# Start of the attention pipeline: the waits in front of the second unit's scores and the gate filler given to the first unit

A Trainium2 kernel in raw Bass, reviewed for correctness before it was run.

## The reference

~~~python
import math, functools
import jax, jax.numpy as jnp
from jax import lax
import numpy as np
D_MODEL = 1024
BATCH = 1
SEQ = 512
DEPTH = 1
HEAD_DIM = 64
N_META = 16
BLOCK_Q = 128
PAD = BLOCK_Q - N_META
SEG_BLOCKS = 8
SUB = 64
RWKV_HEADS = 6
SB_HEADS = 5
FOX_HEADS = 5
RWKV_W = RWKV_HEADS * HEAD_DIM
SB_W = SB_HEADS * HEAD_DIM
FOX_W = FOX_HEADS * HEAD_DIM
DECAY_RANK = 64
ICLR_RANK = 64
N_BRANCH = 3
SHIFT_W = 3 * RWKV_W + DECAY_RANK + ICLR_RANK
REST_W = 3 * SB_W + 3 * FOX_W + FOX_HEADS + N_BRANCH * D_MODEL
D_IN = SHIFT_W + REST_W
N_GROUPS = 4
EXPERTS_PER_GROUP = 4
N_EXPERTS = N_GROUPS * EXPERTS_PER_GROUP
TOP_K = 2
D_EXPERT = 256
NORM_EPS = 1e-6
RWKV_LN_EPS = 64e-5
NEG_INF = -1e30
kernel_name = "hybrid_rwkv7_stickbreak_fox_hiermoe"
def rms_norm(x, g, eps=NORM_EPS):
    xf = x.astype(jnp.float32)
    y = xf * lax.rsqrt(jnp.mean(xf * xf, axis=-1, keepdims=True) + eps)
    return (y * g.astype(jnp.float32)).astype(x.dtype)
def token_shift(u, mu):
    prev = jnp.pad(u, ((0, 0), (1, 0), (0, 0)))[:, :-1]
    return u + (prev - u) * mu
def rwkv7_time_mix(r, k, v, wd, ad, w_up, w0, a_up, a0, k_k, k_a, r_k, ln_g, ln_b):
    dt = r.dtype
    f32 = jnp.float32
    B, L, _ = r.shape
    logw = -jax.nn.softplus(-(w0 + jnp.tanh(wd) @ w_up).astype(f32)) - 0.5
    decay = jnp.exp(-jnp.exp(logw))
    a = jax.nn.sigmoid((a0 + ad @ a_up).astype(f32))
    hs = lambda u: u.astype(f32).reshape(B, L, RWKV_HEADS, HEAD_DIM)
    r, k, v, decay, a = hs(r), hs(k), hs(v), hs(decay), hs(a)
    kk = k * k_k.astype(f32)
    kk = kk / jnp.maximum(jnp.sqrt(jnp.sum(kk * kk, axis=-1, keepdims=True)), 1e-12)
    k = k * (1.0 + (a - 1.0) * k_a.astype(f32))
    def step(S, inp):
        r_t, w_t, k_t, v_t, kk_t, a_t = inp
        sa = jnp.einsum('bhvk,bhk->bhv', S, -kk_t)
        S = (S * w_t[:, :, None, :]
             + sa[..., None] * (kk_t * a_t)[:, :, None, :]
             + v_t[..., None] * k_t[:, :, None, :])
        return S, jnp.einsum('bhvk,bhk->bhv', S, r_t)
    xs = (jnp.moveaxis(r, 1, 0), jnp.moveaxis(decay, 1, 0), jnp.moveaxis(k, 1, 0),
          jnp.moveaxis(v, 1, 0), jnp.moveaxis(kk, 1, 0), jnp.moveaxis(a, 1, 0))
    S0 = jnp.zeros((B, RWKV_HEADS, HEAD_DIM, HEAD_DIM), f32)
    _, y = lax.scan(step, S0, xs)
    y = jnp.moveaxis(y, 0, 1)
    mean = jnp.mean(y, axis=-1, keepdims=True)
    var = jnp.mean(jnp.square(y - mean), axis=-1, keepdims=True)
    y = (y - mean) * lax.rsqrt(var + RWKV_LN_EPS)
    y = y.reshape(B, L, RWKV_W) * ln_g.astype(f32) + ln_b.astype(f32)
    bonus = jnp.sum(r * k * r_k.astype(f32), axis=-1, keepdims=True) * v
    return (y + bonus.reshape(B, L, RWKV_W)).astype(dt)
def to_padded_heads(u, n_heads):
    B, L, _ = u.shape
    u = u.reshape(B, L, n_heads, HEAD_DIM).transpose(0, 2, 1, 3)
    return jnp.pad(u, ((0, 0), (0, 0), (PAD, 0), (0, 0)))
def from_padded_heads(o):
    B, H, T, d = o.shape
    return o[:, :, PAD:].transpose(0, 2, 1, 3).reshape(B, T - PAD, H * d)
def causal_sweep(block_fn, n_blocks):
    outs = []
    for b0 in range(0, n_blocks, SEG_BLOCKS):
        b1 = min(b0 + SEG_BLOCKS, n_blocks)
        outs.append(lax.map(functools.partial(block_fn, key_len=b1 * BLOCK_Q), jnp.arange(b0, b1)))
    return jnp.concatenate(outs, axis=0)
def stick_breaking_attention(q, k, v):
    B, H, T, d = q.shape
    scale = 1.0 / math.sqrt(d)
    f32 = jnp.float32
    def block(i, key_len):
        nsub = key_len // SUB
        kb, vb = k[:, :, :key_len], v[:, :, :key_len]
        q0 = i * BLOCK_Q
        qb = lax.dynamic_slice_in_dim(q, q0, BLOCK_Q, axis=2)
        z = jnp.einsum('bhqd,bhkd->bhqk', qb, kb, preferred_element_type=f32) * scale
        key_pos = jnp.arange(key_len)
        qpos = q0 + jnp.arange(BLOCK_Q)
        mask = (key_pos[None, :] < qpos[:, None]) & (key_pos[None, :] >= PAD)
        log_1mb = jnp.where(mask, jax.nn.log_sigmoid(-z), 0.0)
        lr = log_1mb.reshape(B, H, BLOCK_Q, nsub, SUB)
        j_in = jnp.arange(SUB)
        upper_in = (j_in[:, None] > j_in[None, :]).astype(f32)
        tail_in = jnp.einsum('bhqnj,js->bhqns', lr, upper_in)
        m_blk = jnp.arange(nsub)
        upper_blk = (m_blk[:, None] > m_blk[None, :]).astype(f32)
        later = jnp.einsum('bhqm,mn->bhqn', jnp.sum(lr, axis=-1), upper_blk)
        tail = (tail_in + later[..., None]).reshape(B, H, BLOCK_Q, key_len)
        A = jnp.where(mask, jnp.exp(jax.nn.log_sigmoid(z) + tail), 0.0)
        return jnp.einsum('bhqk,bhkd->bhqd', A.astype(v.dtype), vb)
    out = causal_sweep(block, T // BLOCK_Q)
    return out.transpose(1, 2, 0, 3, 4).reshape(B, H, T, d)
def forgetting_attention(q, k, v, logf_cum):
    B, H, T, d = q.shape
    scale = 1.0 / math.sqrt(d)
    def block(i, key_len):
        kb, vb, fk = k[:, :, :key_len], v[:, :, :key_len], logf_cum[:, :, :key_len]
        q0 = i * BLOCK_Q
        qb = lax.dynamic_slice_in_dim(q, q0, BLOCK_Q, axis=2)
        fq = lax.dynamic_slice_in_dim(logf_cum, q0, BLOCK_Q, axis=2)
        s = jnp.einsum('bhqd,bhkd->bhqk', qb, kb, preferred_element_type=jnp.float32) * scale
        s = s + fq[..., :, None] - fk[:, :, None, :]
        key_pos = jnp.arange(key_len)
        qpos = q0 + jnp.arange(BLOCK_Q)
        mask = (key_pos[None, :] <= qpos[:, None]) & (key_pos[None, :] >= PAD)
        p = jax.nn.softmax(jnp.where(mask, s, NEG_INF), axis=-1)
        return jnp.einsum('bhqk,bhkd->bhqd', p.astype(v.dtype), vb)
    out = causal_sweep(block, T // BLOCK_Q)
    return out.transpose(1, 2, 0, 3, 4).reshape(B, H, T, d)
def hybrid_mixer(n, w_in, rwkv_mu, rwkv_w_up, rwkv_w0, rwkv_a_up, rwkv_a0, rwkv_k_k, rwkv_k_a,
                 rwkv_r_k, rwkv_ln_g, rwkv_ln_b, fox_f_b, fox_q_g, fox_k_g,
                 w_p_rwkv, w_p_sb, w_p_fox, w_out):
    B, L, D = n.shape
    u = n @ w_in
    u_shift = token_shift(u[..., :SHIFT_W], rwkv_mu)
    u_rest = u[..., SHIFT_W:]
    r, k, v, wd, ad = jnp.split(
        u_shift, [RWKV_W, 2 * RWKV_W, 3 * RWKV_W, 3 * RWKV_W + DECAY_RANK], axis=-1)
    sbq, sbk, sbv, fq, fk, fv, f_logit, gates = jnp.split(
        u_rest, [SB_W, 2 * SB_W, 3 * SB_W, 3 * SB_W + FOX_W, 3 * SB_W + 2 * FOX_W,
                 3 * SB_W + 3 * FOX_W, 3 * SB_W + 3 * FOX_W + FOX_HEADS], axis=-1)
    y_a = rwkv7_time_mix(r, k, v, wd, ad, rwkv_w_up, rwkv_w0, rwkv_a_up, rwkv_a0,
                         rwkv_k_k, rwkv_k_a, rwkv_r_k, rwkv_ln_g, rwkv_ln_b)
    y_b = from_padded_heads(stick_breaking_attention(
        to_padded_heads(sbq, SB_HEADS), to_padded_heads(sbk, SB_HEADS), to_padded_heads(sbv, SB_HEADS)))
    fq = rms_norm(fq.reshape(B, L, FOX_HEADS, HEAD_DIM), fox_q_g).reshape(B, L, FOX_W)
    fk = rms_norm(fk.reshape(B, L, FOX_HEADS, HEAD_DIM), fox_k_g).reshape(B, L, FOX_W)
    logf = jax.nn.log_sigmoid((f_logit + fox_f_b).astype(jnp.float32))
    logf = jnp.pad(logf, ((0, 0), (PAD, 0), (0, 0)))
    logf_cum = jnp.cumsum(logf, axis=1).transpose(0, 2, 1)
    y_c = from_padded_heads(forgetting_attention(
        to_padded_heads(fq, FOX_HEADS), to_padded_heads(fk, FOX_HEADS),
        to_padded_heads(fv, FOX_HEADS), logf_cum))
    g = jax.nn.sigmoid(gates).reshape(B, L, N_BRANCH, D)
    merged = (g[:, :, 0] * (y_a @ w_p_rwkv)
              + g[:, :, 1] * (y_b @ w_p_sb)
              + g[:, :, 2] * (y_c @ w_p_fox))
    return merged @ w_out
def hierarchical_moe(n, wg, bg, we, be, w_gate, w_up, w_down):
    B, L, D = n.shape
    t = n.reshape(B * L, D)
    N = t.shape[0]
    lg = (t @ wg + bg).astype(jnp.float32)
    pg = jax.nn.softmax(lg, axis=-1)
    g_idx = jnp.argmax(lg, axis=-1)
    p_group = jnp.take_along_axis(pg, g_idx[:, None], axis=-1)
    le = (t @ we + be).astype(jnp.float32).reshape(N, N_GROUPS, EXPERTS_PER_GROUP)
    le_sel = jnp.take_along_axis(le, g_idx[:, None, None], axis=1)[:, 0]
    top_v, top_i = lax.top_k(le_sel, TOP_K)
    p_top = jax.nn.softmax(top_v, axis=-1)
    expert_id = g_idx[:, None] * EXPERTS_PER_GROUP + top_i
    combine = jnp.sum(jax.nn.one_hot(expert_id, N_EXPERTS, dtype=jnp.float32)
                      * (p_group * p_top)[..., None], axis=1).astype(t.dtype)
    y = jnp.zeros_like(t)
    for e in range(N_EXPERTS):
        he = jax.nn.silu(t @ w_gate[e]) * (t @ w_up[e])
        y = y + combine[:, e:e + 1] * (he @ w_down[e])
    return y.reshape(B, L, D)
def setup_inputs(seed: int = 0) -> dict:
    key = jax.random.key(seed)
    ks = jax.random.split(key, 32)
    f32 = jnp.float32
    nrm = lambda k, shape, s: jax.random.normal(k, shape, f32) * s
    unif = lambda k, shape, lo, hi: jax.random.uniform(k, shape, f32, lo, hi)
    return {
        "x": nrm(ks[0], (BATCH, SEQ, D_MODEL), 1.0),
        "meta_tokens": nrm(ks[1], (N_META, D_MODEL), 1.0),
        "norm1_g": 1.0 + nrm(ks[2], (DEPTH, D_MODEL), 0.02),
        "w_in": nrm(ks[3], (DEPTH, D_MODEL, D_IN), D_MODEL ** -0.5),
        "rwkv_mu": unif(ks[4], (DEPTH, SHIFT_W), 0.0, 1.0),
        "rwkv_w_up": nrm(ks[5], (DEPTH, DECAY_RANK, RWKV_W), 0.1),
        "rwkv_w0": unif(ks[6], (DEPTH, RWKV_W), -6.0, 1.0),
        "rwkv_a_up": nrm(ks[7], (DEPTH, ICLR_RANK, RWKV_W), 0.1),
        "rwkv_a0": nrm(ks[8], (DEPTH, RWKV_W), 0.5),
        "rwkv_k_k": 0.85 + nrm(ks[9], (DEPTH, RWKV_HEADS, HEAD_DIM), 0.05),
        "rwkv_k_a": 1.0 + nrm(ks[10], (DEPTH, RWKV_HEADS, HEAD_DIM), 0.05),
        "rwkv_r_k": nrm(ks[11], (DEPTH, RWKV_HEADS, HEAD_DIM), 0.1),
        "rwkv_ln_g": 1.0 + nrm(ks[12], (DEPTH, RWKV_W), 0.02),
        "rwkv_ln_b": nrm(ks[13], (DEPTH, RWKV_W), 0.02),
        "fox_f_b": unif(ks[14], (DEPTH, FOX_HEADS), 2.0, 6.0),
        "fox_q_g": 1.0 + nrm(ks[15], (DEPTH, HEAD_DIM), 0.02),
        "fox_k_g": 1.0 + nrm(ks[16], (DEPTH, HEAD_DIM), 0.02),
        "w_p_rwkv": nrm(ks[17], (DEPTH, RWKV_W, D_MODEL), RWKV_W ** -0.5),
        "w_p_sb": nrm(ks[18], (DEPTH, SB_W, D_MODEL), SB_W ** -0.5),
        "w_p_fox": nrm(ks[19], (DEPTH, FOX_W, D_MODEL), FOX_W ** -0.5),
        "w_out": nrm(ks[20], (DEPTH, D_MODEL, D_MODEL), D_MODEL ** -0.5),
        "norm2_g": 1.0 + nrm(ks[21], (DEPTH, D_MODEL), 0.02),
        "moe_wg": nrm(ks[22], (DEPTH, D_MODEL, N_GROUPS), D_MODEL ** -0.5),
        "moe_bg": nrm(ks[23], (DEPTH, N_GROUPS), 0.01),
        "moe_we": nrm(ks[24], (DEPTH, D_MODEL, N_EXPERTS), D_MODEL ** -0.5),
        "moe_be": nrm(ks[25], (DEPTH, N_EXPERTS), 0.01),
        "moe_w_gate": nrm(ks[26], (DEPTH, N_EXPERTS, D_MODEL, D_EXPERT), D_MODEL ** -0.5),
        "moe_w_up": nrm(ks[27], (DEPTH, N_EXPERTS, D_MODEL, D_EXPERT), D_MODEL ** -0.5),
        "moe_w_down": nrm(ks[28], (DEPTH, N_EXPERTS, D_EXPERT, D_MODEL), D_EXPERT ** -0.5),
    }
def reference(x, meta_tokens, norm1_g, w_in, rwkv_mu, rwkv_w_up, rwkv_w0, rwkv_a_up, rwkv_a0,
              rwkv_k_k, rwkv_k_a, rwkv_r_k, rwkv_ln_g, rwkv_ln_b, fox_f_b, fox_q_g, fox_k_g,
              w_p_rwkv, w_p_sb, w_p_fox, w_out, norm2_g, moe_wg, moe_bg, moe_we, moe_be,
              moe_w_gate, moe_w_up, moe_w_down):
    B = x.shape[0]
    meta = jnp.broadcast_to(meta_tokens[None].astype(x.dtype), (B, N_META, D_MODEL))
    h = jnp.concatenate([meta, x], axis=1)
    for l in range(DEPTH):
        h = h + hybrid_mixer(rms_norm(h, norm1_g[l]), w_in[l], rwkv_mu[l], rwkv_w_up[l],
                             rwkv_w0[l], rwkv_a_up[l], rwkv_a0[l], rwkv_k_k[l], rwkv_k_a[l],
                             rwkv_r_k[l], rwkv_ln_g[l], rwkv_ln_b[l], fox_f_b[l], fox_q_g[l],
                             fox_k_g[l], w_p_rwkv[l], w_p_sb[l], w_p_fox[l], w_out[l])
        h = h + hierarchical_moe(rms_norm(h, norm2_g[l]), moe_wg[l], moe_bg[l], moe_we[l],
                                 moe_be[l], moe_w_gate[l], moe_w_up[l], moe_w_down[l])
    return h[:, N_META:]
_drawn_inputs = setup_inputs
def setup_inputs(seed=0):
    import zlib
    import numpy as np
    out = dict(_drawn_inputs(seed))
    spreads = {}
    factors = {'rwkv_ln_g': 11.899,
     'rwkv_ln_b': 5.44,
     'fox_q_g': 8.0,
     'fox_k_g': 7.53,
     'moe_bg': 32.246,
     'moe_be': 23.641,
     'norm2_g': 4.523}
    for name, (base, spread) in spreads.items():
        noise = np.random.default_rng([zlib.crc32(name.encode()), seed]).standard_normal(out[name].shape)
        drawn = base * np.exp(spread * noise) if base else spread * noise
        out[name] = __import__('jax').numpy.asarray(drawn.astype(out[name].dtype))
    for name, factor in factors.items():
        out[name] = (out[name] * factor).astype(out[name].dtype)
    return out
~~~

## The kernel before

This version passed the check below.

Parts that the change does not touch are left out, as marked.

~~~python
from contextlib import ExitStack
import concourse.bass as bass
from concourse import mybir
F32 = mybir.dt.float32
U32 = mybir.dt.uint32
I32 = mybir.dt.int32
ALU = mybir.AluOpType
ACT = mybir.ActivationFunctionType
AX = mybir.AxisListType.X
P = 128
D = 1024
DC = D // P
META = 16
SEQ = 512
L = META + SEQ
HALF = L // 2
NT = SEQ // P
HD = 64
RH, SH, FH = 6, 5, 5
RW, SW, FW = RH * HD, SH * HD, FH * HD
RC = RW // P
SHIFT_W = 3 * RW + 2 * HD
SC = SHIFT_W // P
C_SBQ = SHIFT_W
C_SBK = C_SBQ + SW
C_SBV = C_SBK + SW
C_FQ = C_SBV + SW
C_FK = C_FQ + FW
C_FV = C_FK + FW
C_F = C_FV + FW
C_G = C_F + FH
PIECE = 256
RING = 3
WARM = (27, 3, 9)
RING_W = FW + FH
CH = 64
NCH = SEQ // CH
LP = NCH * CH
DECAY_W = META + 1 + NCH * (CH + 1)
POOL_BUFS = 4 * 3 + 4
NG, EPG = 4, 4
NE = NG * EPG
DE = 256
EPS = 1e-6
LN_EPS = 64e-5
DECAY = 0.6065306597126334
NEG = -1e30
EARLY_GATES = 5
EARLY_SLOTS = 3
SHIFT_ORDER = (4, 1, 2, 0, 3)
PARAMS_A, PARAMS_B = 16 * 8, 16 * 16
META_FILL = (("gram", 3), ("H1", 1), ("G1", 2), ("H2", 1), ("G2", 2), ("H3", 1), ("G3", 2), ("U", 2), ("S", 0))
TURN_FILL = 5
LEVEL_FILL = 3
W_FILL = 4
AFFINE_FILL = 3
NORM_AT = ((1, 3), (1, 4), (1, 5), (2, 1), (2, 2), (2, 3))
CAP = 96
NR = NE * CAP // P
T_SPLIT = 4
NOV = SEQ * 2 // (CAP + 1)
N_SUM = NR - 3
MAIN = [EPG * (r % 3) + r // 3 for r in range(NR)]
SHARED = [EPG * 3 + q for q in range(EPG)]
LOADS = [x for q in range(EPG) for x in ((MAIN[3 * q], 3 * q), (SHARED[q], 3 * q + 2), (MAIN[3 * q + 1], 3 * q + 1), (MAIN[3 * q + 2], 3 * q + 2))]
SLOTS = 5
def weight_slots():
    free_after = [-1] * SLOTS
    plan = []
    for e, last in LOADS:
        s = min(range(SLOTS), key=lambda z: (free_after[z], z))
        plan.append((e, s, free_after[s] + 1))
        free_after[s] = last
    return plan
PLAN = weight_slots()
SLOT_OF = {e: s for e, s, _ in PLAN}
TURN_OF = {e: 1 + sum(z == s for _, z, _ in PLAN[:i]) for i, (e, s, _) in enumerate(PLAN)}
SLOT0_LOADS = sum(s == 0 for _, s, _ in PLAN)
KT = [(META + P * i, P) for i in range(NT)] + [(0, META)]
F_AT = 5 * 512 - META
SB, FOX = "sb", "fox"
GROUPS = [((SB, 0), (SB, 1)), ((SB, 2), (SB, 3)), ((SB, 4), (FOX, 4)), ((FOX, 0), (FOX, 1)), ((FOX, 2), (FOX, 3))]
SB_UNITS, FOX_FIRST = 3 * NT, 2 * NT
FOX_N = [META + P * (i + 1) for i in range(NT)]
FOX_AT = [sum(FOX_N[:i]) for i in range(NT + 1)]
UNIT_FILL = ((4, 2), (5, 2), (6, 2), (7, 2))
UNITS = [(g, i) for g in range(len(GROUPS)) for i in range(NT)]
NU = len(UNITS)
heads_of = lambda u, kind: [(j, hh) for j, (k_, hh) in enumerate(GROUPS[UNITS[u][0]]) if k_ == kind]
GATES_H = 8
GATES_LO = 10
def hybrid_layer(nc, x, meta, g1, w_in, mu, w_up, w0, a_up, a0, k_k, k_a, r_k, ln_g, ln_b, f_b, q_g, k_g,
                 wp_r, wp_s, wp_f, w_out, g2, wg, bg, we, be, m_gate, m_up, m_down, out):
    n2_dram = nc.dram_tensor("n2_rows", [SEQ, D], F32, kind="Internal").ap()
    f_dram = nc.dram_tensor("forget_rows", [FH, L], F32, kind="Internal").ap()
    with ExitStack() as ctx:
        def sb(name, shape, dt=F32):
            return ctx.enter_context(nc.sbuf_tensor(name, shape, dt))
        sems = {}
        def sem(name):
            if name not in sems:
                sems[name] = ctx.enter_context(nc.semaphore(name))
            return sems[name]
        ctx.enter_context(nc.allow_non_contiguous_dma("small parameter vectors"))
        ps = ctx.enter_context(nc.psum_tensor("ps", [P, 8, 512], F32))
        psf = ps[:].rearrange("p b n -> p (b n)")
        ident = sb("ident", [P, P])
        ones = sb("ones", [P, P])
        head_ones = sb("head_ones", [P, P])
        tri_lt = sb("tri_lt", [P, P])
        ident2 = sb("ident2", [P, CH])
        centre2 = sb("centre2", [P, CH])
        strict_st = sb("strict_st", [P, CH])
        incl_st = sb("incl_st", [P, CH])
        lev_ts = sb("lev_ts", [P, 6, CH], U32)
        lev_st = sb("lev_st", [P, 6, CH], U32)
        reset = sb("reset", [P, L])
        chan = sb("chan", [P, 64])
        g1c, muc, w0c, a0c = chan[:, 0:8], chan[:, 8:18], chan[:, 18:21], chan[:, 21:24]
        kkc, kac, rkc = chan[:, 24:27], chan[:, 27:30], chan[:, 30:33]
        lgc, lbc = chan[:, 33:36], chan[:, 36:39]
        qgc, kgc, qg8 = chan[:, 39:40], chan[:, 40:41], chan[:, 41:42]
        g2c, eps_c, g2p = chan[:, 42:50], chan[:, 50:51], chan[:, 51:59]
        up_w = sb("up_w", [P, RW])
        fb = sb("fb", [P, FH])
        rbias = sb("rbias", [P, NG + NE])
        rw_pad = sb("rw", [P, DC, 32])
        rw = rw_pad[:, :, 0:NG + NE]
        iota_f = sb("iota_f", [P, P])
        iota_row = sb("iota_row", [P, NE])
        fall_row = sb("fall_row", [P, NE])
        choice_id = sb("choice_id", [P, 2 * NT])
        dump_id = sb("dump_id", [P, 1])
        stat2 = sb("stat2", [P, 4 * NT])
        stat = sb("stat", [P, 16])
        lgT = sb("lgT", [P, P])
        f_min = sb("f_min", [P, 4])
        f_sum = sb("f_sum", [P, 4])
        f_inv = sb("f_inv", [P, 2])
        h = sb("h", [P, NT, D])
        yT_all = sb("yT_all", [P, 9, SEQ])
        yT = [yT_all[:, 3 * i:3 * i + 3, :] for i in range(3)]
        ARENA = 41100
        arena = sb("arena", [P, ARENA])
        at = [0]
        def carve(shape, dt=F32, start=None):
            if start is not None:
                at[0] = start
            n = 1
            for s in shape:
                n *= s
            v = arena[:, at[0]:at[0] + n]
            at[0] += n
            assert at[0] <= ARENA, at[0]
            if len(shape) == 2:
                v = v.rearrange("p (a b) -> p a b", a=shape[0])
# ... lines 157 to 159 left out
        U = carve([SC, L + 1])
        QK = carve([10, L])
        QKV_flat = arena[:, SC * (L + 1):]
        V = carve([5, 2 * SW])
# ... lines 164 to 203 left out
        early_w = yT_all[:, 3:9, :].rearrange("p a n -> p (a n)").rearrange("p (s c n) -> p s c n", s=EARLY_SLOTS, c=DC)
        weights_of_gate = lambda n: early_w[:, n % EARLY_SLOTS, :, :] if n < EARLY_GATES else gate_w[:, (n + 1) % 4, :, :]
        gates_hi = carve([3 * DC - GATES_H - GATES_LO, SEQ])
        gates_lo = carve([GATES_LO, SEQ], start=0)
# ... lines 208 to 265 left out
        N_SHIFT = SC // 2
        N_HOME = N_SHIFT + 5
        LATE_IN = 16
# ... lines 269 to 282 left out
        NF = len(groups)
        STEPS = NF * DC
# ... lines 285 to 293 left out
        HEAD_FILL = STEPS - sum(n_ for _, n_ in pe_order[:last_fill])
# ... lines 295 to 298 left out
        group_bank = lambda f: (0 if f < 2 else 2) + f % 2
        gate_bank = lambda n: (2 if n < EARLY_GATES else 6) + n % 2
        out_bank = lambda t, k: (2 if t == 0 else 4) + k
        def qchunk(kind, i, part):
# ... lines 303 to 305 left out
        def scores_of(u, j0, nh):
            n = FOX_N[UNITS[u][1]]
            stride = 512 if n <= 512 else n
            o = 1536 * (u % 2) + stride * j0
            return psf[:, o:o + nh * stride].rearrange("p (j n) -> p j n", j=nh)[:, :, 0:n]
        def weights_of(u, j0, nh):
            return p_f[:, u % 2, j0:j0 + nh, 0:FOX_N[UNITS[u][1]]]
        block = ctx.enter_context(nc.Block())
        def follow(eng, chain):
# ... lines 315 to 321 left out
        def _(sp):
# ... lines 323 to 332 left out
            load_piece(0)
            par = sem("params_in")
            for dst, src in ((muc, mu.rearrange("(c p) -> p c", p=P)),
                             (w0c, w0.rearrange("(c p) -> p c", p=P)), (a0c, a0.rearrange("(c p) -> p c", p=P)),
# ... lines 337 to 339 left out
                             (rkc, r_k.rearrange("(c h) d -> (h d) c", h=2))):
                sp.dma_start(dst, src).then_inc(par, 16)
            for i in range(1, RING):
                load_piece(i)
            par = sem("g1_in")
            sp.wait_ge(par, 16)
            sp.wait_ge(sem("rw_clear"), 1)
            swapped = lambda z, i: z.rearrange("(c h p) -> h p c", h=2, p=HD)[1 - i]
            for dst, src in ((lgc[0:64], swapped(ln_g, 0)), (lgc[64:128], swapped(ln_g, 1)), (lbc[0:64], swapped(ln_b, 0)), (lbc[64:128], swapped(ln_b, 1)),
# ... lines 349 to 355 left out
                             (rw[:, :, NG:], we.rearrange("(c p) n -> p c n", p=P))):
                sp.dma_start(dst, src).then_inc(par, 16)
            for i in range(RING, len(pieces)):
                if i < N_SHIFT + 3:
# ... lines 360 to 367 left out
            def gate_weights(n):
                if EARLY_SLOTS <= n < EARLY_GATES:
                    sp.wait_ge(sem("gate_psum"), n - EARLY_SLOTS + 1)
                if n >= EARLY_GATES:
                    sp.wait_ge(sem("gate_psum"), n - 3)
                c0 = C_G + (n % 3) * D + (n // 3) * P
                sp.dma_start(weights_of_gate(n), wv[:, :, c0:c0 + P]).then_inc(sem(f"tile_in{n % 4}"), 16)
            sp.wait_ge(sem("fill_psum"), 1 + last_group(N_SHIFT + 2))
            for n in range(EARLY_GATES):
                gate_weights(n)
            sp.wait_ge(sem("dve_phase"), 2)
            sp.wait_ge(sem("act_phase"), 2)
            sp.wait_ge(sem("ln_psum"), RC)
            for n in range(EARLY_GATES, 3 * DC):
                gate_weights(n)
            sp.wait_ge(sem("dve_phase"), 3)
# ... lines 384 to 461 left out
        def _(pool):
# ... lines 463 to 529 left out
            for u in range(SB_UNITS):
                pool.wait_ge(sem("A_exp"), u + 1)
                nh = len(heads_of(u, SB))
                a = p_f[:, u % 2, 0:nh, FOX_N[UNITS[u][1]] - P - META:FOX_N[UNITS[u][1]]]
                done(g.affine_select(out=a, in_=a, pattern=[[0, nh], [-1, P + META]], compare_op=ALU.is_gt, fill=0.0, base=META,
                                     channel_multiplier=1), "A_ready")
                if u < 3:
                    fox_query_scale((0, 1, 4)[u])
                if u == 2:
                    pool.wait_ge(sem("fcum_ready"), 1)
                    g.dma_start(f_dram[:, :], fcum[0:FH, :]).then_inc(sem("f_rows"), 16)
                if u == 3:
# ... lines 542 to 604 left out
        def _(act):
# ... lines 606 to 766 left out
            def softplus_part(u):
# ... lines 768 to 771 left out
                if u >= 2:
                    act.wait_ge(sem("sp_ready"), u - 1)
                e = s_e[:, u % 2, 0:len(hs), 0:FOX_N[UNITS[u][1]]]
                done(a.activation(e, scores_of(u, 0, len(hs)), ACT.Abs))
                done(a.activation(e, e, ACT.Exp, scale=-1.0))
                done(a.activation(e, e, ACT.Ln, bias=1.0), "l_ready")
            def weights(u):
# ... lines 779 to 785 left out
                for j, _ in fx:
                    c = 2 * (u % 2) + j
                    z = p_f[:, u % 2, j, 0:FOX_N[UNITS[u][1]]]
                    ins = a.activation(z, z, ACT.Exp, scale=-1.0, bias=f_min[:, c:c + 1], accum_out=f_sum[:, c:c + 1])
                    done(ins, "p_ready" if j == fx[-1][0] else "act_chain")
            softplus_part(0)
            weights(0)
            softplus_part(1)
            for u, (gi, i) in enumerate(UNITS):
                b0, cols = 3 * (u % 2), slice(i * P, (i + 1) * P)
                act.wait_ge(sem("pT_psum"), u + 1)
                if u >= 2:
                    act.wait_ge(sem("of_psum"), u - 1)
                a.activation(pT[:, u % 2, 1, 0:i + 1, :], ps[:, b0 + 1, 0:(i + 1) * P].rearrange("p (k n) -> p k n", n=P), ACT.Copy).then_inc(sem("pTs_ready"), 1)
                act.wait_ge(sem("of_psum"), u + 1)
                if gi == 2:
                    done(a.activation(yT[1][0:64, 2, cols], ps[0:64, b0 + 2, 256:256 + P], ACT.Copy))
                    done(a.activation(yT[2][64:128, 2, cols], ps[64:128, b0 + 2, 256:256 + P], ACT.Copy), "of_used")
                else:
                    done(a.activation(yT[1][:, gi, cols] if gi < 2 else yT[2][:, gi - 3, cols], ps[:, b0 + 2, 256:256 + P], ACT.Copy), "of_used")
                if u + 1 < NU:
                    weights(u + 1)
# ... lines 808 to 810 left out
            for n in range(3 * DC):
                act.wait_ge(sem("gate_out"), n + 1)
                done(a.activation(gate(n), gate(n), ACT.Sigmoid), "gate_ready")
            done(a.activation(stat[:, 8:9], stat[:, 0:1], ACT.Copy), "act_phase")
# ... lines 815 to 869 left out
        def _(dve):
# ... lines 871 to 902 left out
            AL, BL, KL = (z[:, :, 0:L] for z in (At, Bt, Kt))
# ... lines 904 to 959 left out
            def gate_logits(n):
                dve.wait_ge(sem("gate_psum"), n + 1)
                done(v.tensor_copy(gate(n), ps[:, gate_bank(n), :]), "gate_out")
            dve.wait_ge(sem("g1_in"), PARAMS_B)
            done(tt(rw, rw, g2c.rearrange("p (c a) -> p c a", a=1).broadcast_to([P, DC, NG + NE]), ALU.mult))
# ... lines 965 to 1013 left out
                        gate_logits(0)
            for p in range(RC):
                dve.wait_ge(sem("y_psum"), p + 1)
                done(tt(yT[0][:, p, :], ps[:, 5 + p, :], Y0s[p].rearrange("p n t -> p (n t)"), ALU.add), "y_out_rwkv")
            dve.wait_ge(sem("fill_out"), NF)
            done(tt(flog[:, 0:4, :], flog[:, 0:4, :], fb[:].rearrange("p (a n) -> p a n", a=1).broadcast_to([P, 4, FH]), ALU.add))
            done(tt(flog[0:16, 4, :], flog[0:16, 4, :], fb[0:16, :], ALU.add), "f_pre")
            dve.wait_ge(sem("act_phase"), 2)
            gate_logits(1)
            for c in range(RC + 1):
                if c < RC:
                    dve.wait_ge(sem("ln_psum"), c + 1)
                    done(ts(Kt[:, c, 0:SEQ], ps[:, 6 + c % 2, :], 1.0 / HD, LN_EPS, ALU.mult, ALU.add), "var_ready")
                if c >= 1:
                    var, y_ = Kt[:, c - 1, 0:SEQ], yT[0][:, c - 1, :]
                    dve.wait_ge(sem("rs_ready"), RC + 6 + c)
                    done(tt(y_, y_, var, ALU.mult))
                    done(ts(y_, y_, lgc[:, c - 1:c], lbc[:, c - 1:c], ALU.mult, ALU.add))
                    done(tt(y_, y_, tc_[:, c - 1, META:], ALU.add))
                    if c < RC:
                        gate_logits(c + 1)
            done(v.memset(stat[:, 13:14], 0.0), "dve_phase")
            dve.wait_ge(sem("fcum_psum"), 1)
            done(v.tensor_tensor_scan(fcum[0:FH, :], ones[0:FH, 0:1].broadcast_to([FH, L]), psf[0:FH, F_AT:F_AT + L], 0.0, ALU.mult, ALU.add), "fcum_ready")
            for n in range(RC + 1, EARLY_GATES):
                gate_logits(n)
            dve.wait_ge(sem("ln_psum"), RC)
            dve.wait_ge(sem("fnorm_done"), 6)
            gates_out, steps = EARLY_GATES, 0
            def gates_until(steps):
                nonlocal gates_out
                while gates_out < min(3 * DC, EARLY_GATES + steps // DC):
                    gate_logits(gates_out)
                    gates_out += 1
            def later_keys(u):
                hs, n = heads_of(u, SB), FOX_N[UNITS[u][1]]
                dve.wait_ge(sem("l_ready"), u + 1)
                if u >= 2:
                    dve.wait_ge(sem("pT_psum"), u - 1)
                z, w = scores_of(u, 0, len(hs)), weights_of(u, 0, len(hs))
                done(stt(w, z, 0.0, s_e[:, u % 2, 0:len(hs), 0:n], ALU.max, ALU.add), "sp_ready")
                for j, _ in hs:
                    back = p_f[:, u % 2, j, 0:n][:, ::-1]
                    done(v.tensor_tensor_scan(back, reset[:, L - n:L][:, ::-1], back, 0.0, ALU.mult, ALU.add))
                done(tt(w, z, w, ALU.subtract), "r_ready")
            def biased(u):
                fx, i = heads_of(u, FOX), UNITS[u][1]
                n = FOX_N[i]
                dve.wait_ge(sem("s_ready"), u + 1)
                dve.wait_ge(sem("pT_psum"), u - 1)
                for j, hh in fx:
                    c = 2 * (u % 2) + j
                    ins = v.tensor_tensor_reduce(p_f[:, u % 2, j, 0:n], scores_of(u, j, 1)[:, 0, :], fbias[:, hh, FOX_AT[i]:FOX_AT[i + 1]], -1.0, -NEG, ALU.add, ALU.min,
                                                 f_min[:, c:c + 1])
                    done(ins, "m_ready" if j == fx[-1][0] else "dve_chain")
            def normalised(u):
                fx = heads_of(u, FOX)
                j0, nh, n = fx[0][0], len(fx), FOX_N[UNITS[u][1]]
                dve.wait_ge(sem("p_ready"), u - FOX_FIRST + 1)
                c = 2 * (u % 2) + j0
                done(v.reciprocal(f_inv[:, 0:nh], f_sum[:, c:c + nh]))
                z = weights_of(u, j0, nh)
                done(tt(z, z, f_inv[:, 0:nh].rearrange("p (j a) -> p j a", a=1).broadcast_to([P, nh, n]), ALU.mult), "pn_ready")
            dve.wait_ge(sem("consts_ready"), 3)
            done(v.memset(pT_meta, 0.0))
            later_keys(0)
            for u, (gi, i) in enumerate(UNITS):
                par, b0, nk, fill_ = u % 2, 3 * (u % 2), i + 1, UNIT_FILL[i]
                dve.wait_ge(sem("pT_psum"), u + 1)
                if u >= 2:
                    dve.wait_ge(sem("of_psum"), u - 1)
                done(v.tensor_copy(pT[:, par, 0, 0:nk, :], ps[:, b0, 0:nk * P].rearrange("p (k n) -> p k n", n=P)))
                v.tensor_copy(pT_meta[0:META, par, :, :], ps[0:META, b0 + 2, 0:2 * P].rearrange("p (j n) -> p j n", j=2)).then_inc(sem("pTs_ready"), 1)
                gates_until(steps + fill_[0])
                steps += sum(fill_)
                if u + 1 == FOX_FIRST:
                    dve.wait_ge(sem("consts_ready"), NT + 3)
                if u + 1 < NU:
                    if u + 1 < SB_UNITS:
                        later_keys(u + 1)
                    if u + 1 >= FOX_FIRST:
                        biased(u + 1)
                    if u + 2 == SB_UNITS:
                        done(v.memset(stat[:, 13:14], 0.0), "dve_phase")
                    gates_until(steps)
                    if u + 1 >= FOX_FIRST:
                        normalised(u + 1)
            done(v.memset(stat[:, 13:14], 0.0), "dve_phase")
            for n in range(gates_out, 3 * DC):
                gate_logits(n)
            dve.wait_ge(sem("of_psum"), NU)
            n = 0
            for dc in range(DC):
                for b in range(3):
                    dve.wait_ge(sem("gate_ready"), n + 1)
                    dve.wait_ge(sem("proj_psum"), n + 1)
                    dst = merged[:, dc, :] if b == 0 else macc[:]
                    done(tt(dst, gate(n), ps[:, (0, 1, 2, 3, 4, 5)[n % 6], :], ALU.mult), "proj_used")
                    if b > 0:
                        done(tt(merged[:, dc, :], merged[:, dc, :], macc[:], ALU.add), *(["merged_ready"] if b == 2 else []))
                    n += 1
            def residual(t, k):
                dve.wait_ge(sem("wo_psum"), 2 * t + k + 1)
                if k == 0:
                    dve.wait_ge(sem(f"tile_in{t}"), 16 * (2 + 3 * DC // 4))
                cols = slice(512 * k, 512 * k + 512)
                done(tt(h[:, t, cols], h[:, t, cols], ps[:, out_bank(t, k), :], ALU.add), "wo_used")
            def high_chunks_T(t):
                dve.wait_ge(sem("n2T_psum"), 2 * t + 2)
                done(v.tensor_copy(n2T[:, 4:8, t * P:(t + 1) * P], ps[:, 6 * (t % 2) + 1, :].rearrange("p (c n) -> p c n", c=4)), "n2T_high")
            for t in range(NT):
                residual(t, 0)
                if t >= 1:
                    high_chunks_T(t - 1)
                if t == NT - 1:
                    dve.wait_ge(sem("lgT_psum"), 1)
                    done(v.tensor_copy(lgT[0:32 * (NT - 1), :], ps[0:32 * (NT - 1), 3, 0:P]), "lgT_ready")
                residual(t, 1)
            high_chunks_T(NT - 1)
            NGE = NG + NE
            R = lambda i, w=NE: rt[:, i, 0:NT * w].rearrange("p (t e) -> p t e", t=NT)
            row3 = lambda z, w: z.rearrange("p (t a) -> p t a", a=1).broadcast_to([P, z.shape[-1], w])
            rep = lambda z, w, n=NT: z.rearrange("p (a e) -> p a e", a=1).broadcast_to([P, n, w])
            dve.wait_ge(sem("rstd2_ready"), NT)
            dve.wait_ge(sem("lg_psum"), 1)
            lg_ps = ps[:, 2, 0:NT * 32].rearrange("p (t e) -> p t e", t=NT)[:, :, 0:NGE]
            done(tt(lgx, lg_ps, row3(stat2[:, 2 * NT:3 * NT], NGE), ALU.mult))
            done(tt(lgx, lgx, rep(rbias[:], NGE), ALU.add))
            lg, le = lgx[:, :, 0:NG], lgx[:, :, NG:]
            oh1, oh2 = oh12[:, 0:NT, :], oh12[:, NT:, :]
            def first(onehot, vals, mx, w, tmp):
                done(tt(onehot, vals, row3(mx, w), ALU.is_equal))
                done(tt(onehot, onehot, rep(fall_row[:, 0:w], w), ALU.mult))
                done(v.tensor_reduce(tmp, onehot, AX, ALU.max))
                done(tt(onehot, onehot, row3(tmp, w), ALU.is_equal))
# ... lines 1149 to 1284 left out
        def _(pe):
# ... lines 1286 to 1394 left out
            def gate_products():
                for n in range(3 * DC):
                    pe.wait_ge(sem(f"tile_in{n % 4}"), 16 * (n // 4 + 2))
                    if n >= 2:
                        pe.wait_ge(sem("gate_out"), n - 1)
                    for c in range(DC):
                        ins = mm(ps[:, gate_bank(n), :], weights_of_gate(n)[:, c, :], nT[:, c, META:L], start=(c == 0), stop=(c == DC - 1))
# ... lines 1402 to 1483 left out
                if p == 0:
                    pe.wait_ge(sem("T_ready"), 4)
                side_by_side((7, cm(At), cm(Bt), 0, 0), (0, cm(Bt), cm(At), 0, 1)).then_inc(sem("n_psum"), 1)
                if p >= 1:
                    pe.wait_ge(sem("affine_ready"), 3 * p)
                    pe.wait_ge(sem("y0_ready"), p)
                side_by_side((4, cm(Bt), cm(At), 0, 0), (6, cm(At), idq, 0, 1)).then_inc(sem("nt_psum"), 1)
                fill_qkv(TURN_FILL)
                extra = ((cm(Kt), cm(At)), (vsrc, lambda r, c: centre2[r, :]), (cm(Kt), cm(Rt)), (cm(Kt), idq), (cm(Bt), cm(Rt)))
                for lv in range(1, 6):
                    if lv >= 2:
                        pe.wait_ge(sem("x_out"), 3 + 6 * p + lv - 1)
                    pe.wait_ge(sem("T_ready"), 4 + 6 * p + lv)
                    side_by_side((5, um(NTm), um(Tm), 0, 1), (7, *extra[lv - 1], 0, 0)).then_inc(sem("H_psum"), 1)
                    if (p, lv) in NORM_AT:
                        norm_sums(NORM_AT.index((p, lv)))
                    else:
                        fill_qkv(2)
                    if lv == 1:
                        pe.wait_ge(sem("at_ready"), p + 1)
                    pe.wait_ge(sem("H_ready"), 3 + 5 * p + lv)
                    if lv < 5:
                        side_by_side((6, um(TTm), um(Hm), 1, 0), (4, um(Hm), um(TTm), 1, 1)).then_inc(sem("G_psum"), 1)
                    else:
                        side_by_side((6, um(AKT), um(VT), 0, 1), (4, um(Hm), um(TTm), 1, 1)).then_inc(sem("G_psum"), 1)
                    if (p, lv) == (RC - 1, 5):
                        pe.wait_ge(sem("fill_out"), NF)
                        fill(LEVEL_FILL)
                    fill_qkv(LEVEL_FILL)
                pe.wait_ge(sem("T_ready"), 4 + 6 * p + 6)
                pe.wait_ge(sem("x_out"), 3 + 6 * p + 5)
                side_by_side((5, um(TTm), um(AtT), 1, 0), (7, cm(Bt), idq, 0, 0)).then_inc(sem("w1_psum"), 1)
                pe.wait_ge(sem("akv_ready"), p + 2)
                if p >= 1:
                    pe.wait_ge(sem("fms_ready"), 3 * p)
                side_by_side((0, um(TTm), um(Hm), 1, 0), (1, um(KtT), um(VT), 0, 0, "first")).then_inc(sem("w2_psum"), 1)
                more = fill if p == RC - 1 else fill_qkv
                more(W_FILL)
                pe.wait_ge(sem("w1_ready"), p + 1)
                pe.wait_ge(sem("w2_ready"), p + 2)
                pe.wait_ge(sem("x_out"), 3 + 6 * p + 6)
                side_by_side((4, um(W1), um(BtT), 0, 0), (6, um(VT), um(RKT), 0, 1, "first"))
                side_by_side((5, um(W1), um(RBT), 0, 0), (6, um(W2), um(RBT), 0, 1, "then")).then_inc(sem("q_psum"), 1)
                side_by_side((1, um(BtT), um(W2), 0, 0, "then")).then_inc(sem("d_psum"), 1)
                more(AFFINE_FILL)
            pe.wait_ge(sem("affine_ready"), 3 * RC)
            pe.wait_ge(sem("y0_ready"), RC)
            for c in range(NCH):
                for p in range(RC):
                    if c >= 1:
                        pe.wait_ge(sem("S_ready"), 1 + RC * (c - 1) + p + 1)
                    state = S0[:, p, :] if c == 0 else Ss[p][:, c - 1, :]
                    if c < NCH - 1:
                        for q in range(2):
                            ins = mm(ps[half(q), (0, 1, 4)[p], 0:CH], body(Bt, p)[half(q), c, :], state[half(q), :], start=True, stop=True)
                        ins.then_inc(sem("s_psum"), 1)
                    for q in range(2):
                        ins = mm(ps[half(1 - q), 5 + p, c * CH:(c + 1) * CH], state[half(q), :], body(Rt, p)[half(q), c, :], start=True, stop=True)
                    if c == NCH - 1:
                        ins.then_inc(sem("y_psum"), 1)
                fill(1)
            def scores(u):
                gi, i = UNITS[u]
                grp, n = GROUPS[gi], FOX_N[i]
                stride = 512 if n <= 512 else n
                qs = slice(META + i * P, META + (i + 1) * P)
                if u == 1:
                    pe.wait_ge(sem("gate_out"), EARLY_GATES)
                    pe.wait_ge(sem("fcum_ready"), 1)
                for j, k0, k1 in [(0, 512, n), (0, 0, 512), (1, 0, n - 32), (1, n - 32, n)] if n > 512 else [(0, 0, n), (1, 0, n)]:
                    kind, hh = grp[j]
                    cq, bq = qchunk(kind, hh, 0)
                    ck, _ = qchunk(kind, hh, 1)
                    q64 = slice(bq, bq + 64)
                    o = 1536 * (u % 2) + stride * j
                    if n > 512 and (j, k0) == (1, 0):
                        pe.wait_ge(sem("tail_scores"), gi + 1)
                    if (j, k1 - k0) == (1, 32):
                        pe.wait_ge(sem("of_used"), u - 1)
                    ins = mm(psf[:, o + k0:o + k1], QK[q64, cq, qs], QK[q64, ck, k0:k1], start=True, stop=True)
                    if k0 == 512:
                        ins.then_inc(sem("tail_scores"), 1)
                ins.then_inc(sem("s_ready"), 1)
            scores(0)
            fill(4)
            pe.wait_ge(sem("act_phase"), 2)
            for c in range(RC):
                if c >= 1:
                    pe.wait_ge(sem("var_ready"), c)
                mm(ps[:, 6 + c % 2, :], head_ones[:], Rt[:, c, 0:SEQ], start=True, stop=True).then_inc(sem("ln_psum"), 1)
                fill((3, DC - 1)[c] if c < 2 else 0)
            fill(DC)
            pe.wait_ge(sem("var_ready"), RC)
            pe.wait_ge(sem("f_ready"), 1)
            for i, (k0, r) in enumerate(KT):
                ins = tr(psf[0:FH, F_AT + k0:F_AT + k0 + r], flog[0:r, i, :], ident[0:r, 0:r])
            ins.then_inc(sem("fcum_psum"), 1)
            for u, (gi, i) in enumerate(UNITS):
                grp, room, b0 = GROUPS[gi], UNIT_FILL[i], 3 * (u % 2)
                if u == 0:
                    scores(1)
                fill(room[0])
                if u < SB_UNITS:
                    pe.wait_ge(sem("A_ready"), u + 1)
                if u >= FOX_FIRST:
                    pe.wait_ge(sem("pn_ready"), u - FOX_FIRST + 1)
                for j in range(2):
                    for k in range(i + 1):
                        tr(ps[:, b0 + j, k * P:(k + 1) * P], p_f[:, u % 2, j, META + k * P:META + (k + 1) * P], ident[:])
                if u >= 2:
                    pe.wait_ge(sem("of_used"), u - 1)
                for j in range(2):
                    ins = tr(ps[:, b0 + 2, j * P:(j + 1) * P], p_f[:, u % 2, j, 0:P], ident[:])
                ins.then_inc(sem("pT_psum"), 1)
                fill(room[1])
                pe.wait_ge(sem("pTs_ready"), 2 * (u + 1))
                for k in [*range(i + 1), NT]:
                    for j, (kind, hh) in enumerate(grp):
                        o = ps[64 * j:64 * j + 64, b0 + 2, 256:256 + P]
                        v0 = (0 if kind == SB else SW) + hh * HD
                        seen = pT_meta[:, u % 2, j, :] if k == NT else pT[:, u % 2, j, k, :]
                        ins = mm(o, V[:, k, v0:v0 + HD], seen, start=(k == 0), stop=(k == NT), skip_group_check=True)
                ins.then_inc(sem("of_psum"), 1)
                if u + 2 < NU:
                    scores(u + 2)
            fill(8 * 3 * DC)
            n = 0
            for dc in range(DC):
                pe.wait_ge(sem(f"late{dc % 2}"), LATE_IN + 16 * 6 * (dc // 2 + 1))
                bank = lambda b: (0, 1, 2, 3, 4, 5)[(n + b) % 6]
                for b in range(3):
                    if n + b >= 6:
                        pe.wait_ge(sem("proj_used"), n + b - 5)
                    if (dc, b) == (0, 2):
                        pe.wait_ge(sem("of_used"), NU)
                    for c in range(3 if b == 0 else 2):
                        ins = mm(ps[:, bank(b), :], wpr[dc % 2][:, 3 * b + c, :], yT[b][:, c, :], start=(c == 0), stop=(b == 0 and c == 2), skip_group_check=(b > 0))
                    if b == 0:
                        ins.then_inc(sem("proj_psum"), 1)
                for k in range(2):
                    for b in (1, 2):
                        rs = slice(64 * (b - 1), 64 * b)
                        cols = slice(256 * k, 256 * k + 256)
                        ins = mm(ps[:, bank(b), cols], wpr[dc % 2][rs, 3 * b + 2, :], yT[b][rs, 2, cols], start=False, stop=True, skip_group_check=True)
                        if k == 1:
                            ins.then_inc(sem("proj_psum"), 1)
                n += 3
            pe.wait_ge(sem("wout_in"), 16)
            def second_norm_T(t, part):
                if part == 0 and t >= 2:
                    pe.wait_ge(sem("n2T_low"), t - 1)
                    pe.wait_ge(sem("n2T_high"), t - 1)
                pe.wait_ge(sem("wo_used"), 2 * t + part + 1)
                b = 6 * (t % 2) + part
                for c in range(4):
                    ins = tr(ps[:, b, c * P:(c + 1) * P], h[:, t, (4 * part + c) * P:(4 * part + c + 1) * P], ident[:])
                ins.then_inc(sem("n2T_psum"), 1)
            def first_logits():
                pe.wait_ge(sem("n2T_low"), NT - 1)
                pe.wait_ge(sem("n2T_high"), NT - 1)
                for c in range(DC):
                    for t in range(NT - 1):
                        ins = mm(ps[32 * t:32 * t + 32, 3, 0:P], rw_pad[:, c, :], n2T[:, c, t * P:(t + 1) * P], start=(c == 0), stop=(c == DC - 1))
                ins.then_inc(sem("lgT_psum"), 1)
            def last_logits():
                t = NT - 1
# ... lines 1650 to 1792 left out
_INS = ["x", "meta_tokens", "norm1_g", "w_in", "rwkv_mu", "rwkv_w_up", "rwkv_w0", "rwkv_a_up", "rwkv_a0",
# ... lines 1794 to 1796 left out
def kernel(**inputs):
# ... lines 1798 to 1803 left out
    for name in _INS:
# ... lines 1805 to 1808 left out
        args.append(nc.dram_tensor("in_" + name, a.shape, _mybir.dt.from_np(a.dtype), kind="ExternalInput").ap())
    o = nc.dram_tensor("out_0", (SEQ, D), _mybir.dt.float32, kind="ExternalOutput").ap()
# ... lines 1811 to 1814 left out
~~~

## The change

The change lets TensorE start the scores of attention unit 1 earlier. It waits only until the early gates that share a PSUM bank with those scores have been copied out, instead of waiting for all early gates and the forget-gate cumulative sum. Two more gate-product steps are placed ahead of unit 0's transposes, to keep TensorE busy while the first attention weights are computed. A helper `unit_fill` gives TensorE and VectorE the same step counts.

~~~diff
--- before.py
+++ after.py
@@ -83,10 +83,12 @@
 SB_UNITS, FOX_FIRST = 3 * NT, 2 * NT
 FOX_N = [META + P * (i + 1) for i in range(NT)]
 FOX_AT = [sum(FOX_N[:i]) for i in range(NT + 1)]
 UNIT_FILL = ((4, 2), (5, 2), (6, 2), (7, 2))
+LEAD_FILL = 2
 UNITS = [(g, i) for g in range(len(GROUPS)) for i in range(NT)]
 NU = len(UNITS)
+unit_fill = lambda u: (UNIT_FILL[UNITS[u][1]][0] + (LEAD_FILL if u == 0 else 0), UNIT_FILL[UNITS[u][1]][1])
 heads_of = lambda u, kind: [(j, hh) for j, (k_, hh) in enumerate(GROUPS[UNITS[u][0]]) if k_ == kind]
 GATES_H = 8
 GATES_LO = 10
 def hybrid_layer(nc, x, meta, g1, w_in, mu, w_up, w0, a_up, a0, k_k, k_a, r_k, ln_g, ln_b, f_b, q_g, k_g,
@@ -1077,9 +1079,9 @@
             dve.wait_ge(sem("consts_ready"), 3)
             done(v.memset(pT_meta, 0.0))
             later_keys(0)
             for u, (gi, i) in enumerate(UNITS):
-                par, b0, nk, fill_ = u % 2, 3 * (u % 2), i + 1, UNIT_FILL[i]
+                par, b0, nk, fill_ = u % 2, 3 * (u % 2), i + 1, unit_fill(u)
                 dve.wait_ge(sem("pT_psum"), u + 1)
                 if u >= 2:
                     dve.wait_ge(sem("of_psum"), u - 1)
                 done(v.tensor_copy(pT[:, par, 0, 0:nk, :], ps[:, b0, 0:nk * P].rearrange("p (k n) -> p k n", n=P)))
@@ -1547,10 +1549,9 @@
                 grp, n = GROUPS[gi], FOX_N[i]
                 stride = 512 if n <= 512 else n
                 qs = slice(META + i * P, META + (i + 1) * P)
                 if u == 1:
-                    pe.wait_ge(sem("gate_out"), EARLY_GATES)
-                    pe.wait_ge(sem("fcum_ready"), 1)
+                    pe.wait_ge(sem("gate_out"), EARLY_GATES - 1)
                 for j, k0, k1 in [(0, 512, n), (0, 0, 512), (1, 0, n - 32), (1, n - 32, n)] if n > 512 else [(0, 0, n), (1, 0, n)]:
                     kind, hh = grp[j]
                     cq, bq = qchunk(kind, hh, 0)
                     ck, _ = qchunk(kind, hh, 1)
@@ -1578,9 +1579,9 @@
             for i, (k0, r) in enumerate(KT):
                 ins = tr(psf[0:FH, F_AT + k0:F_AT + k0 + r], flog[0:r, i, :], ident[0:r, 0:r])
             ins.then_inc(sem("fcum_psum"), 1)
             for u, (gi, i) in enumerate(UNITS):
-                grp, room, b0 = GROUPS[gi], UNIT_FILL[i], 3 * (u % 2)
+                grp, room, b0 = GROUPS[gi], unit_fill(u), 3 * (u % 2)
                 if u == 0:
                     scores(1)
                 fill(room[0])
                 if u < SB_UNITS:
~~~

## The check

The check is the build for the chip, then a run in the instruction-level simulator with its race detector on. The run must end, and the outputs must be finite and agree with the reference within bounds. The ways it can end:

A. it passes
B. a data race: two accesses to the same memory (SBUF, PSUM or DRAM) that nothing orders, a PSUM bank conflict among them
C. a semaphore race: a wait that different increments can meet, or an increment or clear that is not ordered with a wait and can change what the wait sees
D. deadlock or hang: instructions wait on each other for ever, whether the build finds the cycle, the simulator stops, or the run times out
E. NaN or inf turns up in an output or on the way
F. wrong values: finite, but they differ from the reference by more than the check allows
G. a read of memory that was never written or still holds another tile's data, or an access out of bounds
H. the build refuses the kernel: no space, an operand or instruction that the hardware rules do not allow, or a check of the builder such as low-precision accumulation
I. the chip stops the program with an error

## The review, before the run

**Banks of `scores(1)`.** `UNITS[1]` is `(0, 1)`, so n = `FOX_N[1]` = 272 and the stride is 512. Head j=0 writes `psf` 1536..1808, which is bank 3 columns 0..272. Head j=1 writes 2048..2320, which is bank 4 columns 0..272. Both write all 128 partitions.

**Early gates.** `gate_bank` puts gates 0..4 in banks 2, 3, 2, 3, 2. The last early gate in bank 3 is gate 3, so `gate_out >= 4` covers bank 3. Gate 4 lies in bank 2, which `scores(1)` does not touch. Unit 0's transposes do write bank 2. They wait for `A_ready`, which follows `A_exp`, `r_ready` from `later_keys(0)`, and `gate_logits(4)` earlier on VectorE. That is safe.

**Forget-gate sum.** `F_AT = 5 * 512 - META` = 2544, so the forget rows occupy 2544..3072. That is bank 4 columns 496..512 plus all of bank 5, on partitions 0..4. VectorE reads them with `v.tensor_tensor_scan(fcum[0:FH, :], ..., psf[0:FH, F_AT:F_AT + L], ...)`.

With RC = 3, VectorE's order is gates 0 and 1, gate 2 at c=1, gate 3 at c=2, the c=3 LayerNorm work, the scan, then gate 4. The old threshold of 5 came after the scan, and `fcum_ready` also ordered it explicitly. The new threshold of 4 is reached at c=2, before the scan. Between `fcum_psum` and `scores(1)`, TensorE now waits on nothing that follows the scan.

The j=1 matmul into bank 4, quadrant 0 is therefore unordered with VectorE's read of the same bank and quadrant. The columns are disjoint (0..272 against 496..512). The Trainium skill's PSUM page says that such a pair still collides and must be guarded per bank and quadrant.

The kernel follows that rule elsewhere. The 32-column score tail waits for `of_used` although ScalarE reads other columns of that bank. `tail_scores` also separates two TensorE writes to one bank that come from different row halves.

A TensorE pair also loses its wait here. The last forget transpose (`KT` entry `(0, META)`) uses rows 0..16 and writes bank 4. The j=1 scores use rows 64..128 and also write bank 4. The `fcum_ready` wait used to separate the two.

By estimated timing the scores may finish before VectorE reaches the scan. Values would then be right, because `start=True` clears written-bits and not data. A detector that works on ordering would still report the pair.

**ScalarE downstream.** `s_ready` = 2 can now arrive early. `softplus_part(1)` comes after `weights(0)`, which needs VectorE's `later_keys(0)`. Writes to `s_e[:, 1]` therefore stay behind the scan.

**Bank 5.** It is next written by unit 1's transposes and `scores(3)`. Both follow `A_ready` for unit 1, hence the scan. Safe.

**Filler counts.** Old steps were 5 × (6+7+8+9) = 150; new steps are 152, exactly the 19 × 8 left after five early gates. Unit 0 now does 6+2 = 8 steps, so gate 5 is complete before TensorE waits on `pTs_ready`. VectorE asks for it in `gates_until(8)` after `later_keys(1)`, so there is no cycle.

In general a gate n started in unit u needs `gate_out >= n-1`. VectorE has released 5 + S//8 gates by the end of unit u−1, which is enough for 7 or 9 further steps. Gates left after the last unit are drained by `range(gates_out, 3*DC)`.

**Gate weights and banks 6/7.** Gate 5's load waits for `dve_phase` 2, `act_phase` 2 and `ln_psum` 3, none of which depend on the new filler. Bank 7 is free after `var_ready` RC.

**Gate storage.** Gate 5 and gate 8 are written somewhat earlier. The `gate(n)` map is not shown, which leaves a small remaining risk of a buffer still in use.

**Shapes, dtypes, numerics.** Unchanged.

The least trusted place is the removed `pe.wait_ge(sem("fcum_ready"), 1)`, with bank 4 shared by the scan and `scores(1)`.

Chances: A 21%, B 70%, C 1%, D 3%, E 0.5%, F 2%, G 1.5%, H 0.5%, I 0.5%.

Forecast: B.

## The result

The version failed with a data race.

~~~text
PsumBankConflict: PSUM bank conflict (core 0): DVE READ(ps) and the earlier PE WRITE(ps) both use PSUM bank 4, partitions 0-31, and nothing orders them: the earlier instruction is PE instruction #2365 and engine DVE is only synchronized with PE instructions through #2363. Two engines may not access one 2048-byte PSUM bank within the same 32-partition quadrant at the same time, reads included and whether or not their bytes overlap (here partitions 0-127 on PE and 0-4 on DVE): the bank is one single-ported RAM per partition and the hardware does not arbitrate. On trn2 the NEFF runs to completion and NRT reports TRAINIUM_NC_ERROR_TYPE_PSUM_COLLISION (NRT_EXEC_COMPLETED_WITH_ERR, code 1004), a colliding read can return corrupted data and a colliding Activation or DVE write is mostly dropped; measured for every pairing of a PE write, an Activation read or write and a DVE read or write in one block, clean across quadrants and across banks. Order the two with a semaphore wait, or put them on different banks. (neuron-cc's scheduler fences such pairs, in a pass concourse does not run; Tile serializes the accesses to each PSUM bank.)
Prior Instruction I-6055 :  PE Matmult out=[dt.float32@ps_set+2048:[[4096, 128], [1, 272]]] in=[dt.float32@arena_set+2636746:[[41100, 64], [1, 272]], dt.float32@arena_set+2635834:[[41100, 64], [1, 128]]] start_tensor_calc=True stop_tensor_calc=True tile_size=(64, 128) tile_position=(64, 0)  update:S[s_ready]++1
Current Instruction I-2507 : DVE TensorScalarPtr wait:S[fcum_psum]>=1 out=[dt.float32@arena_set+24739:[[41100, 5], [1, 528]]] in=[dt.float32@ones_set:[[128, 5], [0, 528]], 0, dt.float32@ps_set+2544:[[4096, 5], [1, 528]]] op0=AluOpType.mult reverse0=False op1=AluOpType.add reverse1=False apply_transpose=False is_tensor_scalar_addr=False is_scalar_tensor_tensor=True is_tensor_tensor_scan=True negate_second_output=False  update:S[fcum_ready]++1
~~~

## The repair

A later version passed the same check. Against the failing version:

~~~diff
--- before.py
+++ after.py
@@ -78,19 +78,19 @@
 SLOT0_LOADS = sum(s == 0 for _, s, _ in PLAN)
 KT = [(META + P * i, P) for i in range(NT)] + [(0, META)]
 F_AT = 5 * 512 - META
 SB, FOX = "sb", "fox"
 GROUPS = [((SB, 0), (SB, 1)), ((SB, 2), (SB, 3)), ((SB, 4), (FOX, 4)), ((FOX, 0), (FOX, 1)), ((FOX, 2), (FOX, 3))]
 SB_UNITS, FOX_FIRST = 3 * NT, 2 * NT
 FOX_N = [META + P * (i + 1) for i in range(NT)]
 FOX_AT = [sum(FOX_N[:i]) for i in range(NT + 1)]
 UNIT_FILL = ((4, 2), (5, 2), (6, 2), (7, 2))
-LEAD_FILL = 2
+LEAD_FILL = 4
 UNITS = [(g, i) for g in range(len(GROUPS)) for i in range(NT)]
 NU = len(UNITS)
 unit_fill = lambda u: (UNIT_FILL[UNITS[u][1]][0] + (LEAD_FILL if u == 0 else 0), UNIT_FILL[UNITS[u][1]][1])
 heads_of = lambda u, kind: [(j, hh) for j, (k_, hh) in enumerate(GROUPS[UNITS[u][0]]) if k_ == kind]
 GATES_H = 8
 GATES_LO = 10
 def hybrid_layer(nc, x, meta, g1, w_in, mu, w_up, w0, a_up, a0, k_k, k_a, r_k, ln_g, ln_b, f_b, q_g, k_g,
                  wp_r, wp_s, wp_f, w_out, g2, wg, bg, we, be, m_gate, m_up, m_down, out):
     n2_dram = nc.dram_tensor("n2_rows", [SEQ, D], F32, kind="Internal").ap()
@@ -1544,19 +1544,20 @@
                     if c == NCH - 1:
                         ins.then_inc(sem("y_psum"), 1)
                 fill(1)
             def scores(u):
                 gi, i = UNITS[u]
                 grp, n = GROUPS[gi], FOX_N[i]
                 stride = 512 if n <= 512 else n
                 qs = slice(META + i * P, META + (i + 1) * P)
                 if u == 1:
-                    pe.wait_ge(sem("gate_out"), EARLY_GATES - 1)
+                    pe.wait_ge(sem("gate_out"), EARLY_GATES)
+                    pe.wait_ge(sem("fcum_ready"), 1)
                 for j, k0, k1 in [(0, 512, n), (0, 0, 512), (1, 0, n - 32), (1, n - 32, n)] if n > 512 else [(0, 0, n), (1, 0, n)]:
                     kind, hh = grp[j]
                     cq, bq = qchunk(kind, hh, 0)
                     ck, _ = qchunk(kind, hh, 1)
                     q64 = slice(bq, bq + 64)
                     o = 1536 * (u % 2) + stride * j
                     if n > 512 and (j, k0) == (1, 0):
                         pe.wait_ge(sem("tail_scores"), gi + 1)
                     if (j, k1 - k0) == (1, 32):
@@ -1575,21 +1576,21 @@
                 fill((3, DC - 1)[c] if c < 2 else 0)
             fill(DC)
             pe.wait_ge(sem("var_ready"), RC)
             pe.wait_ge(sem("f_ready"), 1)
             for i, (k0, r) in enumerate(KT):
                 ins = tr(psf[0:FH, F_AT + k0:F_AT + k0 + r], flog[0:r, i, :], ident[0:r, 0:r])
             ins.then_inc(sem("fcum_psum"), 1)
             for u, (gi, i) in enumerate(UNITS):
                 grp, room, b0 = GROUPS[gi], unit_fill(u), 3 * (u % 2)
+                fill(room[0])
                 if u == 0:
                     scores(1)
-                fill(room[0])
                 if u < SB_UNITS:
                     pe.wait_ge(sem("A_ready"), u + 1)
                 if u >= FOX_FIRST:
                     pe.wait_ge(sem("pn_ready"), u - FOX_FIRST + 1)
                 for j in range(2):
                     for k in range(i + 1):
                         tr(ps[:, b0 + j, k * P:(k + 1) * P], p_f[:, u % 2, j, META + k * P:META + (k + 1) * P], ident[:])
                 if u >= 2:
                     pe.wait_ge(sem("of_used"), u - 1)
~~~

## Which parts matter

Each of these was run through the same check:

- only the part of the repair at lines 87 to 87 (from `LEAD_FILL = 2`) of the failing version: failed with a data race, as before
- only the part of the repair at lines 1553 to 1553 (from `pe.wait_ge(sem("gate_out"), EARLY_GATES - 1)`) of the failing version: passed the check
- only the part of the repair at lines 1584 to 1586 (from `if u == 0:`) of the failing version: failed with a data race ("PsumBankConflict: PSUM bank conflict (core 0): PE WRITE(ps) and the earlier DVE READ(ps) both use PSUM bank 4, partitions 0-31, and nothing orders them: the earlier instruction is DVE instruction #206 and engine PE is only synchronized with DVE instructions through #205. Two engines may not access one 2048-byte PSUM bank within the same 32-partition quadrant at the same time, reads included and whether or not their bytes overlap (here partitions 0-4 on DVE and 0-127 on PE): the bank is one single-ported RAM per partition and the hardware does not arbitra")

## Why

The fault is in the waits at the head of `scores(1)`. The change replaced `pe.wait_ge(sem("gate_out"), EARLY_GATES)` and `pe.wait_ge(sem("fcum_ready"), 1)` with `pe.wait_ge(sem("gate_out"), EARLY_GATES - 1)`.

**The two accesses.** Unit 1 has n = 272 and stride 512. Head j=1 therefore starts at 1536 + 512 = 2048 and writes `psf` 2048..2320, which is bank 4, on all 128 partitions. The message shows this write as `ps_set+2048:[[4096, 128], [1, 272]]`.

`F_AT` is 2544, so the scan on VectorE reads 2544..3072 on partitions 0 to 4. Its first 16 columns are the end of bank 4. The bytes are disjoint, but the bank and quadrant 0 are shared.

**What still ordered them.** VectorE's code order is:
1. gate 2 at c=1 and gate 3 at c=2
2. the LayerNorm work at c=3
3. the `dve_phase` memset
4. the wait on `fcum_psum`
5. the scan
6. gate 4

`gate_out` reaches 4 with gate 3, before the scan. Nothing that TensorE waits for between the forget transposes and `scores(1)` follows the scan.

In the other direction, the scan waits only for `fcum_psum`, which the last forget transpose raises. The two score matmuls come directly after that transpose. This agrees with the message: VectorE is synchronized through PE #2363, and the conflicting write is #2365. The numbering is inferred from code order.

**The repair.** Putting both old waits back passed alone, so that part decides. It is a real cure: `fcum_ready` is raised by the scan itself, so the bank-4 write can start only after the read has ended.

`gate_out >= EARLY_GATES` also lies after the scan, because gate 4 is copied after it in VectorE's order. Whether either restored wait would do without the other was not run.

**The parts that do not matter here.**
- `LEAD_FILL = 4` alone failed as before. It changes only the step counts that TensorE and VectorE share.
- Moving `fill(room[0])` ahead of `scores(1)` alone still raced, with the roles turned round: a PE write against an earlier DVE read.

In the second of these runs TensorE was synchronized through DVE #205 and the scan was #206. That fits a chain from the `dve_phase` memset, through SP's wait for `dve_phase` 2, to the load of gate 5's weights. The memset stands directly before the scan, so the chain stops one instruction short. The filler delays the write, but its own waits do not order it behind the scan.

**Not settled.** **The TensorE pair.** The last forget transpose also writes bank 4, from rows 0 to 16, while head j=1 reads rows 64 to 128. The review raised this TensorE pair, and no run reported it. The repaired waits separate the two as well.

## On a chip

The fault could do harm on a chip: the Trainium skill's PSUM page measured a TensorE write against a VectorE read in one bank and quadrant as `PSUM_COLLISION`, status 1004, even at disjoint columns, and reports that colliding readers mostly get wrong data, less of it for smaller footprints. Here the reader is the forget-gate cumulative sum, so bad values could reach the forgetting attention. Whether the two would overlap in time on a chip is not shown.

## The review in hindsight

The forecast and the cause were both right. The deciding step was to turn `F_AT = 5 * 512 - META` into a bank range. That showed 16 columns of the forget rows spilling into bank 4, where `scores(1)` writes its second head.

The second half was listing VectorE's order and seeing that `gate_out` reaches 4 before the scan. A reader who checked only which gates share a bank with the scores would have found the new threshold correct, because gate 4 really is in bank 2.

The review also did not let its timing estimate, that the scores might finish first, close the question. The simulator did see the PE write first in the failing version. With only the filler moved it saw the DVE read first, and it reported a race both times.

Its extra suspicion, the two TensorE writes into bank 4 from different row halves, was not confirmed by any run. The checks of the filler counts and the gate weights agree with the run that restored only the waits, which kept `LEAD_FILL = 2` and passed. The check of bank 5 was not put to the test, since the restored `fcum_ready` wait orders that bank too.

## What to carry to other kernels

When a wait is lowered or removed, list every access it ordered, not only the one its semaphore is named after; a count of copied gates was also standing behind an unrelated scan. Convert each flat PSUM range into banks and 32-partition quadrants, because a range that begins a few columns before a bank boundary takes in one more bank. Disjoint columns do not make two engines safe in one bank and quadrant, and filler work in front of an access is not by itself an ordering: look at how far the filler's own waits reach.
